# A change to a kernel

A Trainium2 kernel in Tile. Each change is traced through the code before it is run; then its result is given, and at the end why.

## The reference

~~~python
import math
import jax, jax.numpy as jnp
from jax import lax
import numpy as np
D_MODEL = 1024
BATCH = 1
SEQ = 1024
DEPTH = 1
D_CONV_BR = D_MODEL
CONV_A_WIDTH = 3
SSM_EXPAND = 2
D_SSM = SSM_EXPAND * D_MODEL
SSM_HEAD_DIM = 64
SSM_HEADS = D_SSM // SSM_HEAD_DIM
SSM_GROUPS = 4
HEADS_PER_GROUP = SSM_HEADS // SSM_GROUPS
SSM_STATE = 128
SSM_CONV_WIDTH = 4
SSM_CHUNK = 128
D_XBC = D_SSM + 2 * SSM_GROUPS * SSM_STATE
SPLIT_SIZES = (
    D_CONV_BR,
    D_CONV_BR,
    D_CONV_BR,
    D_CONV_BR,
    D_SSM,
    D_XBC,
    SSM_HEADS,
    D_MODEL,
    D_MODEL,
)
N_IN = sum(SPLIT_SIZES)
DEEPNORM_ALPHA = (2 * DEPTH) ** 0.25
DEEPNORM_BETA = (8 * DEPTH) ** -0.25
LN_EPS = 1e-5
RMS_EPS = 1e-5
DT_MIN = 1e-3
DT_MAX = 1e-1
A_INIT_MIN = 1.0
A_INIT_MAX = 16.0
kernel_name = "hybrid_shortconv_ssd_gated_merge_deepnorm"
def layer_norm(x, g, b):
    xf = x.astype(jnp.float32)
    mu = jnp.mean(xf, axis=-1, keepdims=True)
    var = jnp.mean(jnp.square(xf - mu), axis=-1, keepdims=True)
    return ((xf - mu) * lax.rsqrt(var + LN_EPS) * g + b).astype(x.dtype)
def causal_depthwise_conv(x, w):
    k = w.shape[0]
    return lax.conv_general_dilated(
        x, w[:, None, :].astype(x.dtype), window_strides=(1,), padding=[(k - 1, 0)],
        dimension_numbers=("NWC", "WIO", "NWC"), feature_group_count=x.shape[-1])
def gated_group_rmsnorm(y, z, g):
    h = (y * jax.nn.silu(z)).astype(jnp.float32)
    hg = h.reshape(*h.shape[:-1], SSM_GROUPS, -1)
    hg = hg * lax.rsqrt(jnp.mean(jnp.square(hg), axis=-1, keepdims=True) + RMS_EPS)
    return (hg.reshape(h.shape) * g).astype(y.dtype)
def ssd_chunked(x, dt, a, b_mat, c_mat):
    bsz, seq = x.shape[0], x.shape[1]
    q = SSM_CHUNK
    nc = seq // q
    g, r, p, n = SSM_GROUPS, HEADS_PER_GROUP, SSM_HEAD_DIM, SSM_STATE
    x = x.astype(jnp.float32)
    dt = dt.astype(jnp.float32)
    xd = (x * dt[..., None]).reshape(bsz, nc, q, g, r, p)
    a_cum = jnp.cumsum((dt * a).reshape(bsz, nc, q, g, r), axis=2)
    bc = b_mat.astype(jnp.float32).reshape(bsz, nc, q, g, n)
    cc = c_mat.astype(jnp.float32).reshape(bsz, nc, q, g, n)
    causal = jnp.tril(jnp.ones((q, q), dtype=bool))
    seg = a_cum[:, :, :, None] - a_cum[:, :, None, :]
    decay_in = jnp.exp(jnp.where(causal[:, :, None, None], seg, -jnp.inf))
    cb = jnp.einsum("bclgn,bcsgn->bclsg", cc, bc)
    y_diag = jnp.einsum("bclsgr,bcsgrp->bclgrp", cb[..., None] * decay_in, xd)
    decay_to_end = jnp.exp(a_cum[:, :, -1:] - a_cum)
    chunk_states = jnp.einsum("bcsgn,bcsgrp->bcgrpn", bc, xd * decay_to_end[..., None])
    chunk_decay = jnp.exp(a_cum[:, :, -1])
    def step(state, inp):
        dec, new = inp
        return state * dec[..., None, None] + new, state
    init = jnp.zeros((bsz, g, r, p, n), jnp.float32)
    _, prev = lax.scan(step, init, (jnp.moveaxis(chunk_decay, 1, 0), jnp.moveaxis(chunk_states, 1, 0)))
    prev = jnp.moveaxis(prev, 0, 1)
    y_off = jnp.einsum("bclgn,bcgrpn->bclgrp", cc, prev) * jnp.exp(a_cum)[..., None]
    return (y_diag + y_off).reshape(bsz, seq, SSM_HEADS * p)
def setup_inputs(seed: int = 0) -> dict:
    key = jax.random.key(seed)
    ks = jax.random.split(key, 20)
    f32 = jnp.float32
    nrm = lambda k, shape, s: jax.random.normal(k, shape, f32) * s
    x = jax.random.normal(ks[0], (BATCH, SEQ, D_MODEL), f32)
    ln_in_g = 1.0 + nrm(ks[1], (D_MODEL,), 0.02)
    ln_in_b = nrm(ks[2], (D_MODEL,), 0.02)
    w_in = nrm(ks[3], (DEPTH, D_MODEL, N_IN), D_MODEL ** -0.5)
    conv_a_w = nrm(ks[4], (DEPTH, CONV_A_WIDTH, D_CONV_BR), CONV_A_WIDTH ** -0.5)
    w_a_out = nrm(ks[5], (DEPTH, D_CONV_BR, D_MODEL), DEEPNORM_BETA * D_CONV_BR ** -0.5)
    conv_s_w = nrm(ks[6], (DEPTH, SSM_CONV_WIDTH, D_XBC), SSM_CONV_WIDTH ** -0.5)
    conv_s_b = nrm(ks[7], (DEPTH, D_XBC), 0.01)
    u = jax.random.uniform(ks[8], (DEPTH, SSM_HEADS), f32)
    dt0 = jnp.exp(u * (math.log(DT_MAX) - math.log(DT_MIN)) + math.log(DT_MIN))
    dt_bias = dt0 + jnp.log(-jnp.expm1(-dt0))
    a_log = jnp.log(jax.random.uniform(ks[9], (DEPTH, SSM_HEADS), f32, A_INIT_MIN, A_INIT_MAX))
    d_skip = 1.0 + nrm(ks[10], (DEPTH, SSM_HEADS), 0.1)
    norm_s_g = 1.0 + nrm(ks[11], (DEPTH, D_SSM), 0.02)
    w_s_out = nrm(ks[12], (DEPTH, D_SSM, D_MODEL), DEEPNORM_BETA * D_SSM ** -0.5)
    w_o = nrm(ks[13], (DEPTH, D_MODEL, D_MODEL), DEEPNORM_BETA * D_MODEL ** -0.5)
    ln_g = 1.0 + nrm(ks[14], (DEPTH, D_MODEL), 0.02)
    ln_b = nrm(ks[15], (DEPTH, D_MODEL), 0.02)
    return {"x": x, "ln_in_g": ln_in_g, "ln_in_b": ln_in_b, "w_in": w_in,
            "conv_a_w": conv_a_w, "w_a_out": w_a_out, "conv_s_w": conv_s_w, "conv_s_b": conv_s_b,
            "dt_bias": dt_bias, "a_log": a_log, "d_skip": d_skip, "norm_s_g": norm_s_g,
            "w_s_out": w_s_out, "w_o": w_o, "ln_g": ln_g, "ln_b": ln_b}
def reference(x, ln_in_g, ln_in_b, w_in, conv_a_w, w_a_out, conv_s_w, conv_s_b,
              dt_bias, a_log, d_skip, norm_s_g, w_s_out, w_o, ln_g, ln_b):
    bsz, seq = x.shape[0], x.shape[1]
    offsets = np.cumsum(SPLIT_SIZES)[:-1].tolist()
    bc_split = [D_SSM, D_SSM + SSM_GROUPS * SSM_STATE]
    h = layer_norm(x, ln_in_g, ln_in_b)
    for i in range(DEPTH):
        proj = h @ w_in[i]
        u, b_gate, c_gate, z_a, z_s, xbc, dt_raw, g_a, g_s = jnp.split(proj, offsets, axis=-1)
        y_a = jax.nn.silu(z_a) * b_gate * causal_depthwise_conv(c_gate * u, conv_a_w[i])
        y_a = y_a @ w_a_out[i]
        xbc = jax.nn.silu(causal_depthwise_conv(xbc, conv_s_w[i]) + conv_s_b[i])
        xs, bs, cs = jnp.split(xbc, bc_split, axis=-1)
        dt = jax.nn.softplus(dt_raw.astype(jnp.float32) + dt_bias[i].astype(jnp.float32))
        a = -jnp.exp(a_log[i].astype(jnp.float32))
        xs_h = xs.reshape(bsz, seq, SSM_HEADS, SSM_HEAD_DIM)
        y_s = ssd_chunked(xs_h, dt, a,
                          bs.reshape(bsz, seq, SSM_GROUPS, SSM_STATE),
                          cs.reshape(bsz, seq, SSM_GROUPS, SSM_STATE))
        y_s = y_s + (xs_h.astype(jnp.float32) * d_skip[i].astype(jnp.float32)[:, None]).reshape(bsz, seq, D_SSM)
        y_s = gated_group_rmsnorm(y_s.astype(h.dtype), z_s, norm_s_g[i]) @ w_s_out[i]
        mixed = jax.nn.sigmoid(g_a) * y_a + jax.nn.sigmoid(g_s) * y_s
        out = mixed @ w_o[i]
        h = layer_norm(DEEPNORM_ALPHA * h + out, ln_g[i], ln_b[i])
    return h
_drawn_inputs = setup_inputs
def setup_inputs(seed=0):
    import zlib
    import numpy as np
    out = dict(_drawn_inputs(seed))
    spreads = {}
    factors = {'conv_s_b': 8.0, 'd_skip': 4.519, 'norm_s_g': 8.0, 'ln_g': 2.878, 'ln_b': 2.865}
    for name, (base, spread) in spreads.items():
        noise = np.random.default_rng([zlib.crc32(name.encode()), seed]).standard_normal(out[name].shape)
        drawn = base * np.exp(spread * noise) if base else spread * noise
        out[name] = __import__('jax').numpy.asarray(drawn.astype(out[name].dtype))
    for name, factor in factors.items():
        out[name] = (out[name] * factor).astype(out[name].dtype)
    return out
~~~

## The kernel

This version passes the check below. Parts that the changes do not touch are left out, as marked.

~~~python
from contextlib import ExitStack
import concourse.bass as bass
import concourse.tile as tile
from concourse import mybir
from concourse._compat import with_exitstack
F32 = mybir.dt.float32
F32R = mybir.dt.float32r
AF = mybir.ActivationFunctionType
ALU = mybir.AluOpType
PSUM = bass.MemoryType.PSUM
P = 128
L = 1024
D = 1024
KT = D // P
HALF = 512
NCH = 8
H = 32
G = 4
HD = 64
HG = 4
ALPHA = 2.0 ** 0.25
EPS = 1e-5
T_U, T_B, T_C, T_ZA, T_ZS, T_X, T_BM, T_CM, T_GA, T_GS = 0, 8, 16, 24, 32, 48, 64, 68, 72, 80
C_CW, C_CB, C_CA, C_LG, C_LB, C_NG, C_D = 0, 96, 120, 144, 152, 160, 176
@with_exitstack
def trunk_kernel(ctx: ExitStack, tc: tile.TileContext, x, w_in, w_dt, w_a, w_s, w_o, par, con,
                 dt_bias, a_log, ln_in_g, ln_in_b, ln_g, ln_b, out):
    nc = tc.nc
    V, S, Gp, PE, SP = nc.vector, nc.scalar, nc.gpsimd, nc.tensor, nc.sync
    def dram(name, n):
        return [tc.dram_tile([P, L], F32, name=f"{name}{j}") for j in range(n)]
    yag_d, sgs_d, sga_d, ya_d, res_d = (dram(n, KT) for n in ("yag_d", "sgs_d", "sga_d", "ya_d", "res_d"))
    xg_d, gat_d, zs_d = ([tc.dram_tile([P, 4, L], F32, name=f"{n}{g}") for g in range(G)] for n in ("xg_d", "gat_d", "zs_d"))
    bc_d = [tc.dram_tile([P, 2, L], F32, name=f"bc_d{g}") for g in range(G)]
    cum_d = tc.dram_tile([H, L], F32, name="cum_d")
    ecum_d = tc.dram_tile([H, L], F32, name="ecum_d")
    ssq_d = [tc.dram_tile([1, L], F32, name=f"ssq_d{g}") for g in range(G)]
    rst_d = [tc.dram_tile([1, L], F32, name=f"rst_d{g}") for g in range(G)]
    cst = ctx.enter_context(tc.tile_pool(name="cst", bufs=1))
    con_t = cst.tile([P, 512], F32, name="con_t")
    ident, upper, slow, ones = (con_t[:, i * P:(i + 1) * P] for i in range(4))
    par_t = cst.tile([P, 192], F32, name="par_t")
    def pc(col):
        return par_t[:, col:col + 1]
    eps_t = cst.tile([P, 1], F32, name="eps_t")
    V.memset(eps_t, EPS)
    mv_t = cst.tile([P, NCH, 2], F32, name="mv_t")
    rs_t = cst.tile([P, NCH], F32, name="rs_t")
    nb_t = cst.tile([P, NCH], F32, name="nb_t")
    dt_t = cst.tile([P, H, NCH], F32, name="dt_t")
    cum_t = cst.tile([P, H, NCH], F32, name="cum_t")
    dte_t = cst.tile([P, H, NCH], F32, name="dte_t")
    cdec_t = cst.tile([P, H, NCH], F32, name="cdec_t")
    def rsqrt(pool, r, v, n, tag):
        ve = pool.tile([P, n], F32, tag=tag + "a", name=tag + "a")
        q = pool.tile([P, n], F32, tag=tag + "b", name=tag + "b")
        S.activation(q, v, AF.Sqrt, bias=eps_t, scale=1.0)
        V.tensor_scalar(ve, v, EPS, -0.5, ALU.add, ALU.mult)
        V.reciprocal(r, q)
        if n == 1:
            V.scalar_tensor_tensor(q, r, ve, r, ALU.mult, ALU.mult)
        else:
            V.tensor_tensor(q, r, r, ALU.mult)
            V.tensor_tensor(q, q, ve, ALU.mult)
        V.scalar_tensor_tensor(r, q, 1.5, r, ALU.add, ALU.mult)
    def finish_stats(pool, st, mv, rs, nb, tag):
        V.bn_aggr(mv, st)
        rsqrt(pool, rs, mv[:, 1:2], 1, tag)
        V.scalar_tensor_tensor(nb, mv[:, 0:1], -1.0, rs, ALU.mult, ALU.mult)
    def sub_split(lo, full, hi, eng):
        return eng.tensor_tensor(lo, full, hi.bitcast(F32), ALU.subtract)
    def flat(t):
        return t.rearrange("p k f -> p (k f)")
    hp = tc.alloc_tile_pool(name="hp", bufs=1, side="right", reuse_waits="tile")
    ap = ctx.enter_context(tc.tile_pool(name="A", bufs=1, reuse_waits="tile"))
    pa = ctx.enter_context(tc.tile_pool(name="PA", bufs=1, space=PSUM, reuse_waits="tile"))
    est = tc.alloc_tile_pool(name="E", bufs=1, reuse_waits="tile")
    def unit(i, name):
        return hp.tile([P, 2, HALF], F32R, tag=f"q{i}", name=name)
    def full_unit(i, name):
        return hp.tile([P, L], F32, tag=f"q{i}", name=name)
    def otile(name):
        return ap.tile([P, L], F32, tag="O", name=name, bufs=4)
    def cv(name):
        return ap.tile([P, L], F32, tag="cv", name=name, bufs=2)
    def rawt(name):
        return ap.tile([P, HALF], F32, tag="raw", name=name, bufs=8)
    def bank(tag, name):
        return pa.tile([P, HALF], F32, tag=tag, name=name, bufs={"U": 2, "yy": 2}.get(tag, 1))
    B = {}
    PLACE = {"t2": 0, "t1": 1, "t3": 2, "t4": 3}
    def b_unit(n, k):
        i = 4 * k + PLACE[n] if n in PLACE else 16 + 4 * ("b11", "b21", "b22").index(n) + k
        B[n, k] = unit(i, f"{n}_{k}")
        return B[n, k]
    POST = [16 + k for k in range(4)] + [20 + k for k in range(4)]
    POST += [4 * k + PLACE[n] for n in ("t2", "t1", "t3", "t4") for k in range(4)] + [24 + k for k in range(4)]
    n_post = [0]
    def post_unit(name):
        n_post[0] += 1
        return unit(POST[(n_post[0] - 1) % 28], name)
    PROD = {1: ("a11", "b11"), 2: ("a12", "b21"), 3: ("s4", "b22"), 4: ("a22", "t4"),
            5: ("s1", "t1"), 6: ("s2", "t2"), 7: ("s3", "t3")}
    def xp(i):
        return ("cv", T_X + 2 * i, T_X + 2 * i + 1)
    def zp(i):
        return ("zs", T_ZS + 2 * i, T_ZS + 2 * i + 1)
# ... lines 108 to 110 left out
    EARLY = 3
# ... lines 112 to 118 left out
    NP = len(pairs)
    assert NP == 44
    items = [("p", p, j) for p in range(EARLY) for j in (1, 2)]
# ... lines 122 to 126 left out
    items.append(late)
    items += [("a", j, kh) for j in range(KT) for kh in range(2)]
    items += [("s", g, j) for g in range(G) for j in range(KT)]
    LA, LF = 3, 5
    raws, s1s, ops = {}, {}, {}
    def fetch(n):
        if n >= len(items) or items[n][:2] in raws or items[n] in raws:
            return
        kind, i, j = items[n]
        if kind == "p":
            blocks = {}
            for w in ("a11", "a12", "a21", "a22"):
                k0 = (int(w[2]) - 1) * HALF
                r = est.tile([P, HALF], F32, name=f"e{i}_{w}") if i < 2 else rawt(f"raw{i}_{w}")
                SP.dma_start(r, w_in[pairs[i][int(w[1])], :, k0:k0 + HALF])
                blocks[w] = r
            raws[kind, i] = blocks
        else:
            r = rawt(f"raw_{kind}{i}_{j}")
            SP.dma_start(r, w_a[i, :, j * HALF:(j + 1) * HALF] if kind == "a" else
                         w_s[4 * i + j // 2, :, j % 2 * HALF:(j % 2 + 1) * HALF])
            raws[items[n]] = r
    def combine(p):
        if p in s1s:
            return
        r = raws["p", p]
        s1 = est.tile([P, HALF], F32, name=f"es1_{p}") if p < 2 else ap.tile([P, HALF], F32, tag="s1", name=f"s1_{p}")
        Gp.tensor_tensor(s1, r["a21"], r["a22"], ALU.add)
        Gp.tensor_tensor(r["a21"], r["a11"], r["a21"], ALU.subtract)
        Gp.tensor_tensor(r["a11"], s1, r["a11"], ALU.subtract)
        Gp.tensor_tensor(r["a12"], r["a12"], r["a11"], ALU.subtract)
        s1s[p] = {"s1": s1, "s3": r["a21"], "s2": r["a11"], "s4": r["a12"]}
    def prep(n, eng=None):
        if n >= len(items) or n in ops:
            return None
        fetch(n)
        kind, i, j = items[n]
        if kind == "p":
            which = PROD[j][0]
            if which[0] == "s":
                combine(i)
                src = s1s[i][which]
            else:
                src = raws["p", i][which]
        else:
            src = raws[items[n]]
        hi = ap.tile([P, 4, P], F32R, tag="whi", name=f"whi{kind}{i}_{j}", bufs=LA + 1)
        if eng is None:
            S.activation(flat(hi), src, AF.Copy)
        else:
            eng.tensor_copy(flat(hi), src)
        lo = ap.tile([P, 4, P], F32R, tag="wlo", name=f"wlo{kind}{i}_{j}", bufs=LA + 1)
        ops[n] = hi, lo
        return sub_split(flat(lo), src, flat(hi), V)
    xs = []
    for s in range(NCH):
        xt = full_unit(s, f"x{s}")
        SP.dma_start(xt, x[s * P:(s + 1) * P, :])
        xs.append(xt)
        if s == 3:
            SP.dma_start(con_t, con)
            SP.dma_start(par_t, par)
            wdt_raw = rawt("wdt_raw")[:, :KT * H].rearrange("p (k h) -> p k h", k=KT)
            SP.dma_start(wdt_raw, w_dt)
            fetch(0)
    db_t, al_t = (cdec_t.rearrange("p h c -> p (h c)")[:, i * H:(i + 1) * H] for i in range(2))
    SP.dma_start(db_t, dt_bias.partition_broadcast(P))
    SP.dma_start(al_t, a_log.partition_broadcast(P))
    wdt = est.tile([P, KT, 2 * H], F32R, name="wdt")
    warm = rawt("warm")
# ... lines 197 to 199 left out
    for i in range(7):
        PE.matmul(wps, lhsT=warm[:, :P], rhs=warm, start=True, stop=True)
    last = {}
    def q(eng, f):
        if eng in last:
            with tc.issue_after(last[eng].ins):
                ins = f()
        else:
            ins = f()
        last[eng] = ins
        return ins
    lst = {}
    def stats(s, i):
        if i == 0:
            lst[s] = cst.tile([P, 2, 6], F32, tag="lst", name=f"lst{s}", bufs=2)
        q(V, lambda: V.bn_stats(lst[s][:, i, :], xs[s][:, i * HALF:(i + 1) * HALF]))
        if i == 1:
            q(V, lambda: V.bn_aggr(mv_t[:, s, :], lst[s]))
    def factors(s, between=lambda: None):
        ss = slice(s, s + 2)
        ve, r0 = (cst.tile([P, 2], F32, tag=f"ln{i}", name=f"ln{i}_{s}") for i in range(2))
# ... lines 221 to 228 left out
        q(V, lambda: V.scalar_tensor_tensor(nb_t[:, ss], mv_t[:, ss, 0], -1.0, r, ALU.mult, ALU.mult))
    def norm(s, eng):
        xt, r, nb = xs[s], rs_t[:, s:s + 1], nb_t[:, s:s + 1]
        if eng is V:
            q(V, lambda: V.tensor_scalar(xt, xt, r, nb, ALU.mult, ALU.add))
        else:
            q(S, lambda: S.activation(xt, xt, AF.Identity, bias=nb, scale=r))
    hf = [{}, {}]
    def evac(hf_i, k, ps):
        if k % 4 not in hf[hf_i]:
            hf[hf_i][k % 4] = full_unit(8 + 2 * (k % 4) + hf_i, f"hf{hf_i}{k % 4}")
        full = hf[hf_i][k % 4][:, k // 4 * HALF:(k // 4 + 1) * HALF]
        q(S, lambda: S.activation(full, ps, AF.Identity, bias=pc(C_LB + k), scale=pc(C_LG + k)))
        name = {(0, 0): "b11", (0, 1): "b21", (1, 1): "b22"}.get((hf_i, k // 4))
        if name:
            u = b_unit(name, k % 4)
            q(V, lambda: V.tensor_copy(u[:, 0, :], full))
            q(V, lambda: sub_split(u[:, 1, :], full, u[:, 0, :], V))
# ... lines 247 to 281 left out
    def second_half():
        order = (0, 4, 1, 5, 2, 6, 3, 7)
        trs = {k: bank(("c4", "tr", "st")[i % 3], f"tr1{k}") for i, k in enumerate(order)}
        for k in order:
            for s in (4, 5, 7, 6):
                PE.transpose(trs[k][:, s % 4 * P:(s % 4 + 1) * P], xs[s][:, k * P:(k + 1) * P], ident)
            evac(1, k, trs[k])
# ... lines 289 to 302 left out
    def dt_project(hf_i):
        dps = bank("c4", f"dps{hf_i}")
        steps = [(k, "b11") for k in range(4)] + ([(k, "t1") for k in range(4)] if hf_i else [])
        steps += [(k, "b22" if hf_i else "b21") for k in range(4, KT)]
        for i, (k, n) in enumerate(steps):
            u = B[n, k % 4]
            PE.matmul(dps[:2 * H, :], lhsT=wdt[:, k, :], rhs=u[:, 0, :], start=(i == 0), stop=False)
            PE.matmul(dps[:2 * H, :], lhsT=wdt[:, k, :], rhs=u[:, 1, :], start=False, stop=(i == len(steps) - 1))
        S.activation(dT[hf_i][:2 * H, :], dps[:2 * H, :], AF.Copy)
    w4 = []
    def dt_turn():
        trd = bank("tr", "trd")
        trd3 = trd.rearrange("p (c h) -> p c h", c=NCH)
        for c in range(NCH):
            PE.transpose(trd3[:, c, :], dT[c // 4][:2 * H, c % 4 * P:(c % 4 + 1) * P], ident[:2 * H, :2 * H])
        w4.append(cv("w4").rearrange("p (i h c) -> p i h c", i=4, h=H))
        v = w4[0][:, 0]
        S.activation(v, trd3[:, :, 0:H].rearrange("p c h -> p h c"), AF.Copy)
        V.tensor_tensor(v, v, trd3[:, :, H:].rearrange("p c h -> p h c"), ALU.add)
        V.tensor_tensor(v, v, db_t.unsqueeze(2).to_broadcast([P, H, NCH]), ALU.add)
    def dt_values():
        v, e, s1, s2 = (w4[0][:, i] for i in range(4))
        S.activation(e, v, AF.Abs)
        ex = S.activation(e, e, AF.Exp, bias=0.0, scale=-1.0)
        V.tensor_scalar(s1, e, 2.0, None, ALU.add)
        V.reciprocal(s2, s1)
        V.tensor_tensor(s1, e, s2, ALU.mult)
        V.tensor_tensor(s2, s1, s1, ALU.mult)
        V.tensor_scalar(e, s2, 2.0 / 17.0, 2.0 / 15.0, ALU.mult, ALU.add)
        for d in (13, 11, 9, 7, 5, 3, 1):
            V.tensor_tensor(e, e, s2, ALU.mult)
            V.tensor_scalar(e, e, 2.0 / d, None, ALU.add)
        V.tensor_tensor(e, e, s1, ALU.mult)
        V.tensor_scalar(v, v, 0.0, None, ALU.max)
        V.tensor_tensor(dt_t, v, e, ALU.add)
        with tc.issue_after(ex.ins):
            S.activation(al_t, al_t, AF.Exp)
        V.scalar_tensor_tensor(s1, dt_t, -1.0, al_t.unsqueeze(2).to_broadcast([P, H, NCH]), ALU.mult, ALU.mult)
        s1f = s1.rearrange("p h c -> p (h c)")
        pc1 = bank("tr", "pc1")
        PE.matmul(pc1[:, 0:256], lhsT=upper, rhs=s1f, start=True, stop=True)
        PE.matmul(pc1[:, 256:512], lhsT=slow, rhs=s1f, start=True, stop=True)
        cumf = cum_t.rearrange("p h c -> p (h c)")
        V.tensor_copy(cumf, pc1[:, 0:256])
        S.activation(dte_t.rearrange("p h c -> p (h c)"), pc1[:, 256:512], AF.Exp)
        pc2 = bank("st", "pc2")
        PE.matmul(pc2[:, 0:256], lhsT=ones, rhs=s1f, start=True, stop=True)
        S.activation(cdec_t.rearrange("p h c -> p (h c)"), pc2[:, 0:256], AF.Exp)
        for i in range(2):
            PE.transpose(pc2[:, 256 + i * P:256 + (i + 1) * P], cumf[:, i * P:(i + 1) * P], ident)
        ce = cv("ceT")
        cT, eT = (ce[:, i * 256:(i + 1) * 256].rearrange("p (i l) -> p i l", i=2) for i in range(2))
        V.tensor_copy(cT.rearrange("p i l -> p (i l)"), pc2[:, 256:512])
        S.activation(eT.rearrange("p i l -> p (i l)"), pc2[:, 256:512], AF.Exp)
        for i in range(2):
            rows = slice(i * 16, (i + 1) * 16)
            SP.dma_start(cum_d[rows, :].rearrange("h (c l) -> (h c) l", c=NCH), cT[:, i, :])
            SP.dma_start(ecum_d[rows, :].rearrange("h (c l) -> (h c) l", c=NCH), eT[:, i, :])
    kept, taken = {}, set()
    def take(p, o1, o2):
        kind, ta, tb = pairs[p]
        if kind == "uc":
            i = ta - T_U
            V.tensor_tensor(o1, o2, o1, ALU.mult)
            acc = cv(f"acc{i}")
            S.activation(acc, o1, AF.Copy, scale=pc(C_CA + 3 * i + 2))
            for d in (1, 2):
                V.scalar_tensor_tensor(acc[:, d:], o1[:, :L - d], pc(C_CA + 3 * i + 2 - d), acc[:, d:], ALU.mult, ALU.add)
            kept[i] = acc
        elif kind == "bz":
            i = ta - T_B
            acc = kept.pop(i)
            V.tensor_tensor(o1, o1, acc, ALU.mult)
            S.activation(o2, o2, AF.Silu)
            V.tensor_tensor(o2, o2, o1, ALU.mult)
            SP.dma_start(ya_d[i], o2)
        elif kind == "cv":
            for t, r in ((ta, o1), (tb, o2)):
                j = t - T_X
                o = cv(f"cv{t}")
                S.activation(o, r, AF.Identity, bias=pc(C_CB + j), scale=pc(C_CW + 4 * j + 3))
                for d in (1, 2, 3):
                    V.scalar_tensor_tensor(o[:, d:], r[:, :L - d], pc(C_CW + 4 * j + 3 - d), o[:, d:], ALU.mult, ALU.add)
                S.activation(o, o, AF.Silu)
                dst = xg_d[j // 4][:, j % 4, :] if j < 16 else bc_d[(j - 16) % 4][:, (j - 16) // 4, :]
                S.dma_start(dst, o)
        else:
            for t, r in ((ta, o1), (tb, o2)):
                S.activation(r, r, AF.Silu if kind == "zs" else AF.Sigmoid)
                dst = {"zs": lambda: zs_d[(t - T_ZS) // 4][:, (t - T_ZS) % 4, :], "ga": lambda: sga_d[t - T_GA],
                       "gs": lambda: sgs_d[t - T_GS]}[kind]()
                S.dma_start(dst, r)
        taken.add(p)
    sd = {}
    XT, ZS, BC, EM, YT, XD, XW, CB, BS, ST = ({} for _ in range(10))
    def srows(g, c):
        return slice(c * P, (c + 1) * P)
    def s_load(n):
        g, c = divmod(n, NCH)
        cs = srows(g, c)
        for i in range(2):
            EM[n, i] = sd["p"].tile([P, HG, P], F32, tag="em", name=f"em{n}_{i}", bufs=4)
            h0 = 8 * g + 4 * i
            SP.dma_start(EM[n, i], cum_d[h0:h0 + HG, cs].partition_broadcast(P))
        BC[n] = sd["p"].tile([P, 2, P], F32, tag="bc", name=f"bc{n}", bufs=2)
        SP.dma_start(BC[n], bc_d[g][:, :, cs])
    def s_load_x(n):
        g, c = divmod(n, NCH)
        XT[n] = sd["p"].tile([P, 4, P], F32, tag="x", name=f"xT{n}", bufs=2)
        SP.dma_start(XT[n], xg_d[g][:, :, srows(g, c)])
    def s_load_y(n):
        g, c = divmod(n, NCH)
        YT[n] = sd["p"].tile([P, 4, P], F32, tag="y", name=f"y{n}", bufs=2)
        if c > 0:
            for i in range(2):
                src = ecum_d[8 * g:8 * g + 8, srows(g, c)].rearrange("(t i) l -> i t l", i=2)[i]
                SP.dma_start(YT[n][i * HD:(i + 1) * HD], src.partition_broadcast(HD))
    def s_load_z(n):
        g, c = divmod(n, NCH)
        ZS[n] = sd["p"].tile([P, 4, P], F32, tag="z", name=f"z{n}", bufs=2)
        SP.dma_start(ZS[n], zs_d[g][:, :, srows(g, c)])
    def s_decay(n, i):
        g, c = divmod(n, NCH)
        em = EM[n, i]
        for h in range(HG):
            S.activation(em[:, h, :], em[:, h, :], AF.Relu, bias=cum_t[:, 8 * g + 4 * i + h, c:c + 1], scale=-1.0)
        for j in range(2 if i else 0):
            S.activation(EM[n, j], EM[n, j], AF.Exp, bias=0.0, scale=-1.0)
    def s_turn(n, i):
        g, c = divmod(n, NCH)
        ps = bank("tr", f"tr{n}_{i}")
        for t in range(2):
            PE.transpose(ps[:, t * P:(t + 1) * P], XT[n][:, 2 * i + t, :], ident)
        hs = slice(8 * g + 4 * i, 8 * g + 4 * i + HG)
        if i == 0:
            if c < NCH - 1:
                PE.transpose(ps[:, 256:384], BC[n][:, 0, :], ident)
                BS[n] = sd["p"].tile([P, P], F32, tag="bs", name=f"bs{n}", bufs=2)
                S.activation(BS[n], ps[:, 256:384], AF.Copy)
            PE.matmul(ps[:, 384:512], lhsT=BC[n][:, 0, :], rhs=BC[n][:, 1, :], start=True, stop=True)
            CB[n] = sd["p"].tile([P, P], F32, tag="cb", name=f"cb{n}", bufs=1)
            V.tensor_tensor(CB[n], ps[:, 384:512], upper, ALU.mult)
        xd = sd["p"].tile([P, HG, HD], F32, tag="xd", name=f"xd{n}_{i}", bufs=2)
        V.tensor_tensor(xd, ps[:, 0:256].rearrange("p (h d) -> p h d", h=HG),
                        dt_t[:, hs, c].unsqueeze(2).to_broadcast([P, HG, HD]), ALU.mult)
        XD[n, i] = xd
    def s_mask(n):
        for i in range(2):
            V.tensor_tensor(EM[n, i], EM[n, i], CB[n].unsqueeze(1).to_broadcast([P, HG, P]), ALU.mult)
    def s_weigh(n):
        g, c = divmod(n, NCH)
        for i in range(2 if c < NCH - 1 else 0):
            hs = slice(8 * g + 4 * i, 8 * g + 4 * i + HG)
            xw = XW[n, i] = sd["p"].tile([P, HG, HD], F32, tag="xw", name=f"xw{n}_{i}", bufs=2)
            Gp.tensor_tensor(xw, XD[n, i], dte_t[:, hs, c].unsqueeze(2).to_broadcast([P, HG, HD]), ALU.mult)
    YA, YB = {}, {}
    def s_main(n):
        g, c = divmod(n, NCH)
        YA[n] = bank("yy", f"ya{n}")
        if c > 0:
            YB[n] = bank("yy", f"yb{n}")
            for t in range(4):
                PE.matmul(YB[n][:, t * P:(t + 1) * P], lhsT=ST[g][:, t * P:(t + 1) * P], rhs=BC[n][:, 1, :],
                          start=True, stop=True)
        for i in range(2):
            for h in range(HG):
                t, o = 2 * i + h // 2, (h % 2) * HD
                PE.matmul(YA[n][o:o + HD, t * P:(t + 1) * P], lhsT=XD[n, i][:, h, :], rhs=EM[n, i][:, h, :],
                          start=True, stop=True)
        if c < NCH - 1:
            st = bank("st", f"st{n}")
            for i in range(2):
                PE.matmul(st[:, i * 256:(i + 1) * 256], lhsT=BS[n], rhs=XW[n, i].rearrange("p h d -> p (h d)"),
                          start=True, stop=True)
            if c == 0:
                ST[g] = sd["p"].tile([P, HALF], F32, tag="S", name=f"S{g}", bufs=1)
                S.activation(ST[g], st, AF.Copy)
            else:
                s3 = ST[g].rearrange("p (h d) -> p h d", h=8)
                Gp.tensor_tensor(s3, s3, cdec_t[:, 8 * g:8 * g + 8, c].unsqueeze(2).to_broadcast([P, 8, HD]), ALU.mult)
                V.tensor_tensor(ST[g], st, ST[g], ALU.add)
    def s_rows(n):
        g, c = divmod(n, NCH)
        y = YT[n].rearrange("p t l -> p (t l)")
        if c > 0:
            V.tensor_tensor(y, YB[n], y, ALU.mult)
            V.tensor_tensor(y, YA[n], y, ALU.add)
        else:
            S.activation(y, YA[n], AF.Copy)
    def s_gate(n):
        g, c = divmod(n, NCH)
        y = YT[n]
        for t in range(4):
            V.scalar_tensor_tensor(y[:, t, :], XT[n][:, t, :], pc(C_D + 4 * g + t), y[:, t, :], ALU.mult, ALU.add)
        V.tensor_tensor(y, y, ZS[n], ALU.mult)
        z = ZS[n]
        S.activation(z, y, AF.Square)
        Gp.tensor_tensor(z[:, 0:2, :], z[:, 0:2, :], z[:, 2:4, :], ALU.add)
        Gp.tensor_tensor(z[:, 0, :], z[:, 0, :], z[:, 1, :], ALU.add)
    def s_store(n):
        g, c = divmod(n, NCH)
        SP.dma_start(gat_d[g][:, :, srows(g, c)], YT[n])
    def s_sum(n):
        g, c = divmod(n, NCH)
        ps = bank("tr", f"trs{n}")
        PE.matmul(ps[0:1, 256:384], lhsT=ones[:, 0:1], rhs=ZS[n][:, 0, :], start=True, stop=True)
        row = sd["p"].tile([1, P], F32, tag="row", name=f"row{n}", bufs=1)
        S.activation(row, ps[0:1, 256:384], AF.Copy, scale=1.0 / 512.0)
        S.dma_start(ssq_d[g][:, srows(g, c)], row)
        if c == NCH - 1:
            group_rstd(g)
    def group_rstd(g):
        ms = cst.tile([P, NCH], F32, tag="ms", name=f"ms{g}")
        Gp.dma_start(ms, ssq_d[g].squeeze(0).rearrange("(p c) -> p c", c=NCH))
        r = cst.tile([P, NCH], F32, tag="rr", name=f"rr{g}")
        rsqrt(cst, r, ms, NCH, "rq")
        Gp.dma_start(rst_d[g].squeeze(0).rearrange("(p c) -> p c", c=NCH), r)
    NS = G * NCH
    micro = []
    def stage(*fs):
        fs = [f for f in fs if f[1] < NS]
        if fs:
            micro.append((max(f[1] for f in fs) // NCH, fs))
    stage((s_load, 0), (s_load_x, 0))
    stage((s_load, 1), (s_load_x, 1), (s_load_y, 0), (s_load_z, 0))
    stage((s_decay, 0, 0))
    stage((s_decay, 0, 1))
    stage((s_turn, 0, 0))
    stage((s_turn, 0, 1))
    stage((s_mask, 0), (s_weigh, 0))
    for n in range(NS):
        stage((s_main, n), (s_decay, n + 1, 0))
        stage((s_rows, n), (s_decay, n + 1, 1), (s_load, n + 2))
        stage((s_gate, n))
        stage((s_turn, n + 1, 0), (s_load_y, n + 1))
        stage((s_turn, n + 1, 1), (s_store, n), (s_load_x, n + 2))
        stage((s_mask, n + 1))
        stage((s_sum, n), (s_weigh, n + 1), (s_load_z, n + 1))
    def start_post():
        sd["p"].release()
        xp_ = sd["x"] = tc.alloc_tile_pool(name="X", bufs=1, reuse_waits="tile")
        for k in range(KT):
            r = xtile(k % 7, f"ya{k}")
            SP.dma_start(r, ya_d[k])
            ya_raw[k] = r
    def xtile(i, name, dt=F32, shape=(P, L)):
        return sd["x"].tile(list(shape), dt, tag=f"x{i}", name=name)
    ya_raw, Y, acc, sga, M, WO = {}, {}, {}, {}, {}, {}
    def halves(s, k, src):
        for hf_i in range(2):
            u = Y[s, k, hf_i] = post_unit(f"{s}_{k}{hf_i}")
            part = src[:, hf_i * HALF:(hf_i + 1) * HALF]
            S.activation(u[:, 0, :], part, AF.Copy)
            sub_split(u[:, 1, :], part, u[:, 0, :], V)
    def prep_y(g, k):
        rb = otile(f"rb{g}_{k}")
        Gp.dma_start(rb, rst_d[g].squeeze(0).partition_broadcast(P))
        y = otile(f"gt{4 * g + k}")
        Gp.dma_start(y, gat_d[g][:, k, :])
        V.scalar_tensor_tensor(y, y, pc(C_NG + 4 * g + k), rb, ALU.mult, ALU.mult)
        halves(f"y{g}", k, y)
    n_bank = [0]
    def pbank(name):
        n_bank[0] += 1
        return bank(("U", "cx", "yy", "tr", "U", "c4", "yy", "st")[n_bank[0] % 8], name)
    def mm3(ps, hi, lo, k, u, start, stop):
        PE.matmul(ps, lhsT=hi[:, k, :], rhs=u[:, 0, :], start=start, stop=False)
        PE.matmul(ps, lhsT=hi[:, k, :], rhs=u[:, 1, :], start=False, stop=False)
        PE.matmul(ps, lhsT=lo[:, k, :], rhs=u[:, 0, :], start=False, stop=stop)
    hcols = (slice(0, HALF), slice(HALF, L))
    abank = {}
    def item_a(j, kh, hi, lo):
        if kh == 0:
            sga[j] = otile(f"sga{j}")
            SP.dma_start(sga[j], sga_d[j])
        for hf_i in range(2):
            if kh == 0:
                abank[hf_i] = pbank(f"p_wa{j}_{hf_i}")
            for k in range(4):
                mm3(abank[hf_i], hi, lo, k, Y["a", 4 * kh + k, hf_i], kh == 0 and k == 0, kh == 1 and k == 3)
        if kh == 1:
            for hf_i in range(2):
                V.tensor_tensor(sga[j][:, hcols[hf_i]], abank[hf_i], sga[j][:, hcols[hf_i]], ALU.mult)
            SP.dma_start(yag_d[j], sga[j])
            if 1 <= j < 5:
                prep_y(0, j - 1)
    gy = {}
    def load_gy(j):
        for n, src in (("sg", sgs_d), ("yg", yag_d)):
            gy[n, j] = otile(f"{n}{j}")
            SP.dma_start(gy[n, j], src[j])
    def split_wo(k, hf_i, u):
        r = rawt(f"raw_wo{k}_{hf_i}")
        SP.dma_start(r, w_o[k, :, hcols[hf_i]])
        WO[k, hf_i] = u
        S.activation(u[:, 0, :], r, AF.Copy)
        sub_split(u[:, 1, :], r, u[:, 0, :], V)
    norm_t = {}
    def residual(s):
# ... lines 602 to 608 left out
        S.activation(r, r, AF.Identity, bias=nb_t[:, s:s + 1], scale=rs_t[:, s:s + 1])
        Gp.tensor_tensor(r, r, norm_t["ag"], ALU.mult)
        Gp.tensor_tensor(r, r, norm_t["ab"], ALU.add)
        Gp.dma_start(res_d[s], r)
    def item_s(g, j, hi, lo):
        if g == 0:
            acc[j] = xtile(j, f"acc{j}") if j < 7 else cv("acc7")
        ps = [pbank(f"p_ws{g}_{j}_{i}") for i in range(2)]
        for hf_i in range(2):
            for k in range(4):
                mm3(ps[hf_i], hi, lo, k, Y[f"y{g}", k, hf_i], k == 0, k == 3)
        if g < 3 and 1 <= j < 5:
            prep_y(g + 1, j - 1)
        if g == 1:
            residual(j)
        if g == 3 and j < KT - 1:
            load_gy(j + 1)
        for hf_i in range(2):
            sl = hcols[hf_i]
            part = acc[j][:, sl]
            if g == 0:
                S.activation(part, ps[hf_i], AF.Copy)
                continue
            V.tensor_tensor(part, ps[hf_i], part, ALU.add)
            if g == 3:
                V.tensor_tensor(part, part, gy["sg", j][:, sl], ALU.mult)
                V.tensor_tensor(part, part, gy["yg", j][:, sl], ALU.add)
                u = M[j, hf_i] = post_unit(f"m{j}_{hf_i}")
                S.activation(u[:, 0, :], part, AF.Copy)
                sub_split(u[:, 1, :], part, u[:, 0, :], V)
        if g == 2 and j == KT - 1:
            load_gy(0)
        if g == 3:
            if j < 4:
                split_wo(j, 0, unit(POST[8 + j], f"wo{j}_0"))
            if 1 <= j < 5:
                split_wo(3 + j, 0, xtile(j - 1, f"wo{3 + j}_0", F32R, (P, 2, HALF)))
            if j == 5:
                for n, i, src in (("lg", 4, ln_g), ("lb", 5, ln_b)):
                    norm_t[n] = xtile(i, n)
                    SP.dma_start(norm_t[n], src.partition_broadcast(P))
    U, C4, O = {}, {}, {}
    EBANK = {(0, 1): "U", (1, 1): "yy", (2, 1): "yy", (0, 2): "cx", (1, 2): "U", (2, 2): "cx",
             (0, 3): "c4", (1, 3): "tr", (2, 3): "st", (0, 5): "cx", (1, 5): "tr", (2, 5): "st",
             (0, 4): "cx", (1, 4): "tr", (2, 4): "st"}
    def item_p(p, j, hi, lo):
        early = p < EARLY
        if j == 1:
            U[p] = bank(EBANK[p, 1] if early else "U", f"pU{p}")
            O[p] = otile(f"oa{p}") if p != 2 else est.tile([P, L], F32, name="oa2"), \
                otile(f"ob{p}") if p != 2 else est.tile([P, L], F32, name="ob2")
# ... lines 660 to 663 left out
        elif j in (5, 3):
# ... lines 665 to 678 left out
        if j == 1:
            S.activation(oal, ps, AF.Copy)
        elif j == 2:
            V.tensor_tensor(oal, ps, oal, ALU.add)
        elif j == 4:
            V.tensor_tensor(obl, ps, obl, ALU.add)
            if early:
                take(p, *O.pop(p))
        elif early:
            if j == 3:
                S.activation(oah, ps, AF.Copy)
            elif j == 6:
                V.tensor_tensor(oah, ps, oah, ALU.add)
            elif j == 5:
                V.tensor_tensor(oah, ps, oah, ALU.add)
                S.activation(obh, ps, AF.Copy)
            else:
                V.tensor_tensor(obh, ps, obh, ALU.add)
                S.activation(obl, ps, AF.Copy)
        elif j == 6:
            S.activation(oah, ps, AF.Copy)
        elif j == 7:
            S.activation(obl, ps, AF.Copy)
            V.tensor_tensor(obh, C4[p], obl, ALU.add)
        elif j == 3:
            V.tensor_tensor(oah, ps, oah, ALU.add)
            take(p, *O.pop(p))
    for n, (kind, i, j) in enumerate(items):
        for m in range(n, n + LF + 1):
            fetch(m)
        for m in range(n, n + LA + 1):
            prep(m)
        hi, lo = ops.pop(n)
        ops[n] = None
        if kind == "p":
            item_p(i, j, hi, lo)
            if n == 2 * EARLY - 1:
                dt_project(0)
                second_half()
            if n == 3 * EARLY - 1:
                quarter_sums()
            if n == 4 * EARLY + 1:
                dt_project(1)
                dt_turn()
            if n == 7 * EARLY - 2:
                dt_values()
            if n == 7 * EARLY - 1:
                est.release()
                sd["p"] = tc.alloc_tile_pool(name="S", bufs=1, reuse_waits="tile")
            elif n >= 7 * EARLY and micro:
                if group_at[micro[0][0]] in taken:
                    for f, *a in micro.pop(0)[1]:
                        f(*a)
                if not micro:
                    start_post()
            if i == NP - 1 and j in (2, 6, 5, 7):
                assert not micro
                for k in range(2):
                    kk = 2 * (2, 6, 5, 7).index(j) + k
                    halves("a", kk, ya_raw[kk])
        elif kind == "a":
            item_a(i, j, hi, lo)
        else:
            item_s(i, j, hi, lo)
    for k in range(KT):
        split_wo(k, 1, unit(POST[12 + k], f"wo{k}_1"))
    lg, lb = norm_t["lg"], norm_t["lb"]
    res, st = {}, {}
    def load_res(s):
        res[s] = otile(f"res{s}")
        SP.dma_start(res[s], res_d[s])
    def project(s, i, lo, n):
        sl = slice(lo, lo + n)
        ps = pbank(f"p_wo{s}_{i}")[:, :n]
        for k in range(KT):
            mh, ml = (M[k, s // 4][:, v, s % 4 * P:(s % 4 + 1) * P] for v in range(2))
            w = WO[k, lo // HALF]
            cols = slice(lo % HALF, lo % HALF + n)
            PE.matmul(ps, lhsT=mh, rhs=w[:, 0, cols], start=(k == 0), stop=False)
            PE.matmul(ps, lhsT=mh, rhs=w[:, 1, cols], start=False, stop=False)
            PE.matmul(ps, lhsT=ml, rhs=w[:, 0, cols], start=False, stop=(k == KT - 1))
        V.tensor_tensor(res[s][:, sl], ps, res[s][:, sl], ALU.add)
        V.bn_stats(st[s][:, i, :], res[s][:, sl])
    def norm_out(s, n):
        last_row = s == NCH - 1
        r = res[s]
        mv = cst.tile([P, 2], F32, tag="mv", name=f"mv{s}", bufs=2)
        rs, nb = (cst.tile([P, 1], F32, tag="w" + n_, name=f"{n_}{s}", bufs=2) for n_ in ("rs", "nb"))
# ... lines 767 to 779 left out
    for s in range(NCH):
        if s != 1:
            st[s] = cst.tile([P, 3, 6], F32, tag="st", name=f"st{s}", bufs=2)
        if s == 0:
            st[1] = cst.tile([P, 3, 6], F32, tag="st", name="st1", bufs=2)
# ... lines 785 to 803 left out
    def tiles(m):
        k, n = m.shape
        return m.reshape(k // P, P, n // P, P).transpose(2, 1, 0, 3).reshape(n // P, P, k)
    def cols(m):
        return m.reshape(-1, P).T
# ... lines 809 to 831 left out
def kernel(**inputs):
# ... lines 833 to 839 left out
    for name, a in _layout(inputs).items():
        a = _np.ascontiguousarray(a)
        arrays[f"in_{name}_dram"] = a
        args.append(nc.dram_tensor(f"in_{name}_dram", a.shape, _mybir.dt.from_np(a.dtype), kind="ExternalInput").ap())
    args.append(nc.dram_tensor("out_0_dram", (L, D), F32, kind="ExternalOutput").ap())
# ... lines 845 to 849 left out
~~~

## The check

Each version is built for the chip and then run in the instruction-level simulator with its race detector on. The run must end, and the outputs must be finite and agree with the reference within bounds. A version can fail by a data race, a semaphore race, a deadlock, NaN or inf, wrong values, a read of memory that it has not written, or a refusal by the build. The simulator fills memory that was never written with NaN and refuses most reads of bytes that still belong to an earlier tile. Tile gives a tile its slot at its first write; tiles of one tag take their slots in the order in which the code first writes them, while other ready work may be reordered; a deadlock over slots is found when the kernel is built.

## Change 1, to the kernel above

~~~diff
--- before.py
+++ after.py
@@ -26,7 +26,17 @@
 def trunk_kernel(ctx: ExitStack, tc: tile.TileContext, x, w_in, w_dt, w_a, w_s, w_o, par, con,
                  dt_bias, a_log, ln_in_g, ln_in_b, ln_g, ln_b, out):
     nc = tc.nc
-    V, S, Gp, PE, SP = nc.vector, nc.scalar, nc.gpsimd, nc.tensor, nc.sync
+    pinned = [False]
+    class Queue:
+        def __init__(self, engine):
+            self.engine = engine
+        def __getattr__(self, name):
+            f = getattr(self.engine, name)
+            def issue(*a, **k):
+                ins = f(*a, **k)
+                return tc.keep_in_program_order(ins) if pinned[0] else ins
+            return issue
+    V, S, Gp, PE, SP = (Queue(e) for e in (nc.vector, nc.scalar, nc.gpsimd, nc.tensor, nc.sync))
     def dram(name, n):
         return [tc.dram_tile([P, L], F32, name=f"{name}{j}") for j in range(n)]
     yag_d, sgs_d, sga_d, ya_d, res_d = (dram(n, KT) for n in ("yag_d", "sgs_d", "sga_d", "ya_d", "res_d"))
@@ -150,34 +160,55 @@
         if p in s1s:
             return
         r = raws["p", p]
-        s1 = est.tile([P, HALF], F32, name=f"es1_{p}") if p < 2 else ap.tile([P, HALF], F32, tag="s1", name=f"s1_{p}")
+        s1, s2 = (est.tile([P, HALF], F32, name=f"e{n}_{p}") if p < 2 and n == "s1" else
+                  r["a11"] if p < 2 else ap.tile([P, HALF], F32, tag=n, name=f"{n}_{p}") for n in ("s1", "s2"))
         Gp.tensor_tensor(s1, r["a21"], r["a22"], ALU.add)
-        Gp.tensor_tensor(r["a21"], r["a11"], r["a21"], ALU.subtract)
-        Gp.tensor_tensor(r["a11"], s1, r["a11"], ALU.subtract)
-        Gp.tensor_tensor(r["a12"], r["a12"], r["a11"], ALU.subtract)
-        s1s[p] = {"s1": s1, "s3": r["a21"], "s2": r["a11"], "s4": r["a12"]}
-    def prep(n, eng=None):
+        if p < 2:
+            Gp.tensor_tensor(r["a21"], r["a11"], r["a21"], ALU.subtract)
+            Gp.tensor_tensor(s2, s1, r["a11"], ALU.subtract)
+        else:
+            Gp.tensor_tensor(s2, s1, r["a11"], ALU.subtract)
+            Gp.tensor_tensor(r["a21"], r["a11"], r["a21"], ALU.subtract)
+        s1s[p] = {"s1": s1, "s3": r["a21"], "s2": s2}
+    def combine_last(p):
+        if "s4" in s1s[p]:
+            return
+        a12 = raws["p", p]["a12"]
+        Gp.tensor_tensor(a12, a12, s1s[p]["s2"], ALU.subtract)
+        s1s[p]["s4"] = a12
+    def source(n):
+        kind, i, j = items[n]
+        if kind != "p":
+            return raws[items[n]]
+        which = PROD[j][0]
+        if which[0] == "s":
+            combine(i)
+            if which == "s4":
+                combine_last(i)
+            return s1s[i][which]
+        return raws["p", i][which]
+    his = {}
+    def prep_hi(n, eng=None):
+        if n >= len(items) or n in his:
+            return
+        fetch(n)
+        src = source(n)
+        kind, i, j = items[n]
+        hi = his[n] = ap.tile([P, 4, P], F32R, tag="whi", name=f"whi{kind}{i}_{j}", bufs=LA + 1)
+        if eng is None:
+            S.activation(flat(hi), src, AF.Copy)
+        else:
+            eng.tensor_copy(flat(hi), src)
+    def prep_lo(n):
         if n >= len(items) or n in ops:
             return None
-        fetch(n)
         kind, i, j = items[n]
-        if kind == "p":
-            which = PROD[j][0]
-            if which[0] == "s":
-                combine(i)
-                src = s1s[i][which]
-            else:
-                src = raws["p", i][which]
-        else:
-            src = raws[items[n]]
-        hi = ap.tile([P, 4, P], F32R, tag="whi", name=f"whi{kind}{i}_{j}", bufs=LA + 1)
-        if eng is None:
-            S.activation(flat(hi), src, AF.Copy)
-        else:
-            eng.tensor_copy(flat(hi), src)
-        lo = ap.tile([P, 4, P], F32R, tag="wlo", name=f"wlo{kind}{i}_{j}", bufs=LA + 1)
-        ops[n] = hi, lo
-        return sub_split(flat(lo), src, flat(hi), V)
+        lo = ap.tile([P, 4, P], F32R, tag="wlo", name=f"wlo{kind}{i}_{j}", bufs=LA)
+        ops[n] = his[n], lo
+        return sub_split(flat(lo), source(n), flat(his[n]), V)
+    def prep(n, eng=None):
+        prep_hi(n, eng)
+        return prep_lo(n)
     xs = []
     for s in range(NCH):
         xt = full_unit(s, f"x{s}")
@@ -363,36 +394,47 @@
         kind, ta, tb = pairs[p]
         if kind == "uc":
             i = ta - T_U
-            V.tensor_tensor(o1, o2, o1, ALU.mult)
-            acc = cv(f"acc{i}")
-            S.activation(acc, o1, AF.Copy, scale=pc(C_CA + 3 * i + 2))
-            for d in (1, 2):
-                V.scalar_tensor_tensor(acc[:, d:], o1[:, :L - d], pc(C_CA + 3 * i + 2 - d), acc[:, d:], ALU.mult, ALU.add)
-            kept[i] = acc
+            def scale():
+                kept[i] = cv(f"acc{i}")
+                S.activation(kept[i], o1, AF.Copy, scale=pc(C_CA + 3 * i + 2))
+            def conv():
+                acc = kept[i]
+                for d in (1, 2):
+                    V.scalar_tensor_tensor(acc[:, d:], o1[:, :L - d], pc(C_CA + 3 * i + 2 - d), acc[:, d:], ALU.mult, ALU.add)
+            steps = [lambda: V.tensor_tensor(o1, o2, o1, ALU.mult), scale, conv]
         elif kind == "bz":
             i = ta - T_B
-            acc = kept.pop(i)
-            V.tensor_tensor(o1, o1, acc, ALU.mult)
-            S.activation(o2, o2, AF.Silu)
-            V.tensor_tensor(o2, o2, o1, ALU.mult)
-            SP.dma_start(ya_d[i], o2)
+            def first():
+                V.tensor_tensor(o1, o1, kept.pop(i), ALU.mult)
+                S.activation(o2, o2, AF.Silu)
+            steps = [first, lambda: V.tensor_tensor(o2, o2, o1, ALU.mult), lambda: SP.dma_start(ya_d[i], o2)]
         elif kind == "cv":
-            for t, r in ((ta, o1), (tb, o2)):
+            o = {}
+            def conv(t, r):
                 j = t - T_X
-                o = cv(f"cv{t}")
-                S.activation(o, r, AF.Identity, bias=pc(C_CB + j), scale=pc(C_CW + 4 * j + 3))
+                o[t] = cv(f"cv{t}")
+                S.activation(o[t], r, AF.Identity, bias=pc(C_CB + j), scale=pc(C_CW + 4 * j + 3))
                 for d in (1, 2, 3):
-                    V.scalar_tensor_tensor(o[:, d:], r[:, :L - d], pc(C_CW + 4 * j + 3 - d), o[:, d:], ALU.mult, ALU.add)
-                S.activation(o, o, AF.Silu)
-                dst = xg_d[j // 4][:, j % 4, :] if j < 16 else bc_d[(j - 16) % 4][:, (j - 16) // 4, :]
-                S.dma_start(dst, o)
-        else:
-            for t, r in ((ta, o1), (tb, o2)):
+                    V.scalar_tensor_tensor(o[t][:, d:], r[:, :L - d], pc(C_CW + 4 * j + 3 - d), o[t][:, d:], ALU.mult, ALU.add)
+            def close(t):
+                j = t - T_X
+                S.activation(o[t], o[t], AF.Silu)
+                S.dma_start(xg_d[j // 4][:, j % 4, :] if j < 16 else bc_d[(j - 16) % 4][:, (j - 16) // 4, :], o[t])
+            steps = [lambda: conv(ta, o1), lambda: conv(tb, o2), lambda: close(ta), lambda: close(tb)]
+        else:
+            def gate(t, r):
                 S.activation(r, r, AF.Silu if kind == "zs" else AF.Sigmoid)
-                dst = {"zs": lambda: zs_d[(t - T_ZS) // 4][:, (t - T_ZS) % 4, :], "ga": lambda: sga_d[t - T_GA],
-                       "gs": lambda: sgs_d[t - T_GS]}[kind]()
-                S.dma_start(dst, r)
-        taken.add(p)
+                S.dma_start({"zs": lambda: zs_d[(t - T_ZS) // 4][:, (t - T_ZS) % 4, :], "ga": lambda: sga_d[t - T_GA],
+                             "gs": lambda: sgs_d[t - T_GS]}[kind](), r)
+            steps = [lambda: gate(ta, o1), lambda: gate(tb, o2)]
+        steps[-1] = (lambda f: lambda: (f(), taken.add(p)))(steps[-1])
+        if p < EARLY:
+            for f in steps:
+                f()
+        else:
+            for d, f in enumerate(steps):
+                later.setdefault(now[0] + d, []).append(f)
+    later, now = {}, [0]
     sd = {}
     XT, ZS, BC, EM, YT, XD, XW, CB, BS, ST = ({} for _ in range(10))
     def srows(g, c):
@@ -419,7 +461,7 @@
                 SP.dma_start(YT[n][i * HD:(i + 1) * HD], src.partition_broadcast(HD))
     def s_load_z(n):
         g, c = divmod(n, NCH)
-        ZS[n] = sd["p"].tile([P, 4, P], F32, tag="z", name=f"z{n}", bufs=2)
+        ZS[n] = sd["p"].tile([P, 4, P], F32, tag="z", name=f"z{n}", bufs=1)
         SP.dma_start(ZS[n], zs_d[g][:, :, srows(g, c)])
     def s_decay(n, i):
         g, c = divmod(n, NCH)
@@ -455,7 +497,7 @@
             hs = slice(8 * g + 4 * i, 8 * g + 4 * i + HG)
             xw = XW[n, i] = sd["p"].tile([P, HG, HD], F32, tag="xw", name=f"xw{n}_{i}", bufs=2)
             Gp.tensor_tensor(xw, XD[n, i], dte_t[:, hs, c].unsqueeze(2).to_broadcast([P, HG, HD]), ALU.mult)
-    YA, YB = {}, {}
+    YA, YB, NS_ = {}, {}, {}
     def s_main(n):
         g, c = divmod(n, NCH)
         YA[n] = bank("yy", f"ya{n}")
@@ -480,7 +522,11 @@
             else:
                 s3 = ST[g].rearrange("p (h d) -> p h d", h=8)
                 Gp.tensor_tensor(s3, s3, cdec_t[:, 8 * g:8 * g + 8, c].unsqueeze(2).to_broadcast([P, 8, HD]), ALU.mult)
-                V.tensor_tensor(ST[g], st, ST[g], ALU.add)
+                NS_[n] = st
+    def s_state(n):
+        if n in NS_:
+            g = n // NCH
+            V.tensor_tensor(ST[g], NS_[n], ST[g], ALU.add)
     def s_rows(n):
         g, c = divmod(n, NCH)
         y = YT[n].rearrange("p t l -> p (t l)")
@@ -495,8 +541,10 @@
         for t in range(4):
             V.scalar_tensor_tensor(y[:, t, :], XT[n][:, t, :], pc(C_D + 4 * g + t), y[:, t, :], ALU.mult, ALU.add)
         V.tensor_tensor(y, y, ZS[n], ALU.mult)
+    def s_square(n):
+        S.activation(ZS[n], YT[n], AF.Square)
+    def s_fold(n):
         z = ZS[n]
-        S.activation(z, y, AF.Square)
         Gp.tensor_tensor(z[:, 0:2, :], z[:, 0:2, :], z[:, 2:4, :], ALU.add)
         Gp.tensor_tensor(z[:, 0, :], z[:, 0, :], z[:, 1, :], ALU.add)
     def s_store(n):
@@ -533,11 +581,11 @@
     for n in range(NS):
         stage((s_main, n), (s_decay, n + 1, 0))
         stage((s_rows, n), (s_decay, n + 1, 1), (s_load, n + 2))
-        stage((s_gate, n))
-        stage((s_turn, n + 1, 0), (s_load_y, n + 1))
-        stage((s_turn, n + 1, 1), (s_store, n), (s_load_x, n + 2))
-        stage((s_mask, n + 1))
-        stage((s_sum, n), (s_weigh, n + 1), (s_load_z, n + 1))
+        stage((s_gate, n), (s_state, n))
+        stage((s_turn, n + 1, 0), (s_square, n), (s_load_y, n + 1))
+        stage((s_turn, n + 1, 1), (s_fold, n), (s_store, n), (s_load_x, n + 2))
+        stage((s_mask, n + 1), (s_weigh, n + 1))
+        stage((s_sum, n), (s_load_z, n + 1))
     def start_post():
         sd["p"].release()
         xp_ = sd["x"] = tc.alloc_tile_pool(name="X", bufs=1, reuse_waits="tile")
@@ -703,11 +751,28 @@
         elif j == 3:
             V.tensor_tensor(oah, ps, oah, ALU.add)
             take(p, *O.pop(p))
+    first_of = {}
+    for n, it in enumerate(items):
+        if it[0] == "p" and it[2] == 1:
+            first_of[n] = it[1]
+    START = 7 * EARLY
     for n, (kind, i, j) in enumerate(items):
-        for m in range(n, n + LF + 1):
-            fetch(m)
-        for m in range(n, n + LA + 1):
-            prep(m)
+        now[0] = n
+        pinned[0] = kind == "p" and n >= START
+        for k in range(n, n + LF + 1):
+            fetch(k)
+        if n >= START and n + 2 in first_of:
+            combine(first_of[n + 2])
+        if n >= START and n - 2 in first_of:
+            combine_last(first_of[n - 2])
+        if n < START or kind != "p":
+            for k in range(n, n + LA + 1):
+                prep_hi(k)
+                if k < n + LA:
+                    prep_lo(k)
+        else:
+            prep_hi(n + LA)
+            prep_lo(n + LA - 1)
         hi, lo = ops.pop(n)
         ops[n] = None
         if kind == "p":
@@ -720,12 +785,19 @@
             if n == 4 * EARLY + 1:
                 dt_project(1)
                 dt_turn()
-            if n == 7 * EARLY - 2:
+            if n == START - 2:
                 dt_values()
-            if n == 7 * EARLY - 1:
+            if n == START - 1:
                 est.release()
                 sd["p"] = tc.alloc_tile_pool(name="S", bufs=1, reuse_waits="tile")
-            elif n >= 7 * EARLY and micro:
+        elif kind == "a":
+            item_a(i, j, hi, lo)
+        else:
+            item_s(i, j, hi, lo)
+        for f in later.pop(n, ()):
+            f()
+        if kind == "p" and n >= START:
+            if micro:
                 if group_at[micro[0][0]] in taken:
                     for f, *a in micro.pop(0)[1]:
                         f(*a)
@@ -736,10 +808,6 @@
                 for k in range(2):
                     kk = 2 * (2, 6, 5, 7).index(j) + k
                     halves("a", kk, ya_raw[kk])
-        elif kind == "a":
-            item_a(i, j, hi, lo)
-        else:
-            item_s(i, j, hi, lo)
     for k in range(KT):
         split_wo(k, 1, unit(POST[12 + k], f"wo{k}_1"))
     lg, lb = norm_t["lg"], norm_t["lb"]
~~~

### Trace

1. The hunks in order.
   - `Queue` wraps the five engines. While `pinned[0]` is set, every instruction goes through `tc.keep_in_program_order`.
   - `combine` gains a tag `s2` in pool A for p >= 2. `combine_last` is split off, and `prep` becomes `prep_hi` plus `prep_lo`. `wlo` goes from 4 slots to 3.
   - `take` becomes steps placed in `later` for p >= 3. `taken.add` moves to the last step.
   - `z` goes from 2 slots to 1.
   - `s_state`, `s_square` and `s_fold` are split off, and the stages are regrouped.
   - The main loop sets `pinned[0] = kind == "p" and n >= START` with START = 21, calls combines early, and runs `later` and then one stage after the item.

2. Space. One `s2` tile is 512*4 = 2048 bytes per partition. One `wlo` slot fewer saves 4*128*4 = 2048. Pool A is therefore level, and pool S shrinks by 2048 for `z`. No growth.

3. `wlo` with 3 slots. At n=0 the loop writes hi0 lo0 hi1 lo1 hi2 lo2 hi3. At n=1 it writes lo3 (slot of lo0, read by item 0) and hi4 (slot of hi0). At n=21 hi reaches 24 and lo reaches 23, whose slot was lo20's, read at n=20. In the `a` phase lo n+2 follows item n-1. Three are live at most. Calls of `prep` in the unprinted lines before the loop cannot be traced.

4. Does a combine destroy a source before its split?
   - For p < 2, `s2` is `r["a11"]`. The order is lo k, then hi k+1, so a11 and a12 are split before the first s item calls `combine`.
   - For p >= 4, `combine` runs at f-2, while `prep_lo(f)` still has to read a11 in the same iteration. Only a21 is overwritten, as `a11 - a21`, and a11 stays.
   - `combine_last` runs at f+2 and overwrites a12. With j=2 at f+1 (pair 3) or f+2 (later pairs), its lo was emitted at f-1 or f.
   - The values are s2 = a21+a22-a11 and s4 = a12-s2, unchanged.
   - The single `s1` and `s2` slots: `combine(p)` at f-2 follows lo of item f-1, written at f-3, so readers of pair p-1 come first even when pinned. A delayed `late` item is partly unseen, but s3 and s4 live in raw tiles.

5. Does `combine_last(3)` meet a missing key? If pair 3 begins at 21, the call comes at n=23. `prep_hi` has reached item 25 by n=22. The order printed as `(2, 6, 5, 7)` puts j=6 (s2) among these, which calls `combine(3)`. No fault is visible.

6. Chunk stages.
   - `z` with one slot: `stage((s_sum, n), (s_load_z, n + 1))` calls `s_sum` first, so the last reader precedes the next load in the code.
   - `s_square(n)` overwrites ZS after `s_gate` read it. `s_fold` follows on GpSimd, then `s_sum` on TensorE.
   - `s_state(n)` reads bank `st` before the next `s_main`, and ST is read by `s_main(n+1)` after it. GpSimd scales ST in `s_main` after the `YB` matmuls read it.
   - No GpSimd operand is in PSUM: ST, `cdec_t`, ZS, XD and `dte_t` are SBUF. This agrees with the Trainium skill's PSUM page, which bars GpSimd from PSUM.
   - With n=31 the mask stage is empty and is dropped. `s_weigh(n+1)` after `s_mask(n+1)` has its XD.

7. `later`. A pair's take falls at its j=3. A `uc` pair finishes its convolution two items later, long before a `bz` pair could pop it. The O tag has 4 slots for two pairs, and steps end at most three items after the take, before pair p+2 begins. For `cv`, both convolutions now precede either `close`, so both `cv` slots are needed at once. An accumulator kept across such a pair would block it, but the order of `pairs` is left out.

8. Pinning and slots. A pinned queue can stall for ever where a tile's first write stands in front of work that the old tile's last reader needs. In the printed code one place has that form. `start_post` does:
   - `r = xtile(k % 7, f"ya{k}")` and `SP.dma_start(r, ya_d[k])` for k = 0..7.
   - The tags are x0..x6, each with one slot, and ya7 takes x0 again. Its DMA must wait until ya0 is released.
   - ya0 is read by `halves("a", kk, ya_raw[kk])` with kk = 0, at `i == NP - 1 and j == 2`.

9. Who stands behind ya7's DMA? `start_post` runs inside `if kind == "p" and n >= START`, where pinning is on, so every later SP DMA of the phase keeps its place behind ya7. Those include `SP.dma_start(r, w_in[...])` from `fetch(n + 5)`. The Trainium skill's DMA page states that a wait happens on the issuing sequencer before dispatch, so a blocked ya7 holds the SP queue. Before the change the scheduler could emit ready fetches ahead of ya7.

10. Does halves(0) need such a fetch? Pairs from 3 on take seven items each, so pair 43 starts near 7*43 = 301 and j=2 is near n=302. Its raws are fetched near n = 296. The split `S.activation(flat(hi), src, AF.Copy)` for item 301 is emitted at n = 298 on ScalarE, pinned in front of the ScalarE copies of `halves`. If `start_post` ran before about n = 296, the chain is: ya7 waits for halves(0), halves(0) waits on ScalarE behind the split of pair 43 (or of an earlier pair), the split waits for its raw, and the raw waits behind ya7 on SP. That is a cycle.

11. When does `start_post` run? It runs when `micro` empties.
    - Stages: 7 opening ones plus 32*7 less the empty mask stage of n=31, so 7 + 224 - 1 = 230.
    - One stage runs per item once its group is in `taken`. Starting at n=21 without stalls, the last runs at 250.
    - If group 0 needs its five pairs (two x, one B/C, two z), the start is near n=36 and the end near 265.
    - To reach 296 the stages would have to stall about 45 items in all after 21. The `assert not micro` caps the end at 302.
    - So only an end within roughly 296 to 302 escapes the cycle. `group_at` and `pairs` are left out, so the stalls cannot be counted exactly.

12. Does another route release x0 sooner? The reads of ya0 are only those in `halves`. Pool X is one slot per tag, and the `post_unit` units that halves(0) takes are b11's, free after j=1 of the last pair, so halves(0) cannot move forward either. TensorE also stalls when weights stop arriving.

13. Weighing. Splits, combines, `z`, `s_state` and the steps close on printed lines, with the `cv` order unseen. The remaining fault is the eighth ya load, which reuses x0 on a pinned SP queue ahead of weight fetches that its own release depends on. It is certain unless the chunk stages happen to end within the last few items, and the count leaves about fifty items of slack. The forecast is a deadlock over slot x0, found when the kernel is built. The reservation is the unseen pair order.

Verdict before the run: it deadlocks (chance of passing: 36 in 100).

### Result

The version passed the check.

## Why change 1 passed

A near version produced NaN or inf:

~~~text
NonfiniteError: ya_d0_81 has 131072 nan elements, 100%
~~~

From that version to this one:

~~~diff
--- before.py
+++ after.py
@@ -433,6 +433,6 @@
                 f()
         else:
-            for i, f in enumerate(steps):
-                later.setdefault(now[0] + i, []).append(f)
+            for d, f in enumerate(steps):
+                later.setdefault(now[0] + d, []).append(f)
     later, now = {}, [0]
     sd = {}
~~~

The risk lies in `take`. For p >= 3 its steps run after `take` has gone through the loop that files them, and Python closures read an enclosing name when called.

`scale`, `conv` and `first`, and the lambda with `SP.dma_start(ya_d[i], o2)`, all read `i`, set by `i = ta - T_U` or `i = ta - T_B`. The passing version files steps with `for d, f in enumerate(steps)`, so `i` keeps its value. No step reads `take`'s own `d`: each convolution binds a local `d`. `f` is passed as an argument to the wrapper of `steps[-1]`, and `t` and `r` are parameters.

The near version wrote `for i, f in enumerate(steps)`. Both "uc" and "bz" have three steps, so `i` ended at 2 for every delayed pair of these two kinds. Each delayed `bz` pair then stored to `ya_d[2]`, and convolution columns and `kept` also used 2. `ya_d[0]` had no writer. The message agrees: `ya_d0_81` is NaN in all 131072 elements, which is 128 * 1024, a whole tile. `start_post` loads it with `SP.dma_start(r, ya_d[k])`. The deciding rule is late binding of Python closures, read from the code.

On a chip. No chip run of this version is shown, and a pass in the simulator leaves that open.

The trace in hindsight. Step 7 examined the delays of the steps but never asked which names they capture; the four closures that read `i` and the filing loop would have shown both the risk and its closure.

Steps 9 to 13 made the verdict. Step 9 took `tc.keep_in_program_order` to hold back every later SP DMA, without a printed definition. Step 11 said that the stalls could not be counted exactly, yet step 13 called the deadlock certain unless the stages end in the last few items. The build passed, so the cycle on `x0` does not occur in this version; whether stalls bring `start_post` late enough or the ordering is weaker is not shown by any run. The "fifty items of slack" is also inconsistent: the end moves to about 265 by step 11's own estimate, leaving 31 to 296. The count of 230 stages is right. The result gives no support to the one fault that the trace forecast.

To carry over. When straight-line code is turned into delayed closures, list each captured name and check that nothing in the enclosing function, the filing loop included, rebinds it before the closures run.
